# A change to a kernel

A Trainium2 kernel in raw Bass. Each change is traced through the code before it is run; then its result is given, and at the end why.

## The inputs

From the reference program:

~~~python
D_MODEL = 1024
BATCH = 1
SEQ = 512
DEPTH = 2
N_MIXERS = 2
HEAD_DIM = 64
V_DIM = 2 * HEAD_DIM
N_HEADS = D_MODEL // V_DIM
QK_WIDTH = N_HEADS * 2 * HEAD_DIM
V_WIDTH = N_HEADS * V_DIM
ROT_DIM = HEAD_DIM // 4
ROPE_THETA = 500000.0
Q_BLOCK = 128
CONV_WIDTH = 3
CONV_DIM = D_MODEL
D_FF = 4 * D_MODEL
EPS = 1e-6
N_ATTN = (DEPTH + 1) // 2
N_CONV = DEPTH // 2
N_A_LAYERS = DEPTH // 2
N_B_LAYERS = DEPTH - N_A_LAYERS
DN_ALPHA = (2 * DEPTH) ** 0.25
DN_BETA = (8 * DEPTH) ** -0.25
SSD_EXPAND = 2
SSD_D_INNER = SSD_EXPAND * D_MODEL
SSD_HEAD_DIM = 64
SSD_N_HEADS = SSD_D_INNER // SSD_HEAD_DIM
SSD_N_GROUPS = 8
SSD_HEADS_PER_GROUP = SSD_N_HEADS // SSD_N_GROUPS
SSD_D_STATE = 128
SSD_CONV = 4
SSD_CHUNK = 128
SSD_GN = SSD_N_GROUPS * SSD_D_STATE
SSD_CONV_DIM = SSD_D_INNER + 2 * SSD_GN
SSD_IN_DIM = 2 * SSD_D_INNER + 2 * SSD_GN + SSD_N_HEADS
SSD_DT_MIN = 0.001
SSD_DT_MAX = 0.1
MLA_N_HEADS = D_MODEL // 128
MLA_Q_RANK = 384
MLA_KV_RANK = 256
MLA_NOPE = 128
def setup_inputs(seed=0):
    out = dict(first_inputs(seed))
    for name, value in second_inputs(seed + 1).items():
        if name != "x":
            out[name + "_2"] = value
    return out
def setup_inputs(seed=0):
    import zlib
    import numpy as np
    out = dict(_drawn_inputs(seed))
    spreads = {}
    factors = {'attn_lambda_q2': 8.0,
     'norm_mlp_post': 3.092,
     'ssd_conv_b_2': 8.0,
     'ssd_D_2': 8.0,
     'ssd_norm_g_2': 8.0,
     'kv_norm_g_2': 8.0,
     'kv_up_k_2': 3.083,
     'q_down_proj_2': 2.676,
     'q_norm_g_2': 8.0,
     'q_up_proj_2': 2.731,
     'ffn_conv_b_2': 6.678}
    for name, (base, spread) in spreads.items():
        noise = np.random.default_rng([zlib.crc32(name.encode()), seed]).standard_normal(out[name].shape)
        drawn = base * np.exp(spread * noise) if base else spread * noise
        out[name] = __import__('jax').numpy.asarray(drawn.astype(out[name].dtype))
    for name, factor in factors.items():
        out[name] = (out[name] * factor).astype(out[name].dtype)
    return out
~~~

## The kernel

This version passes the check below. Parts that the changes do not touch are left out, as marked.

~~~python
import math
from contextlib import ExitStack, contextmanager
import numpy as np
import concourse.bass as bass
from concourse import mybir
F32 = mybir.dt.float32
F32R = mybir.dt.float32r
I32 = mybir.dt.int32
ACT = mybir.ActivationFunctionType
ALU = mybir.AluOpType
AX_X = mybir.AxisListType.X
P = 128
T = 512
TB = T // P
D = 1024
DT_ = D // P
HEADS = 8
NEG = -float(2 ** 100)
SEED = 8
# ... lines 20 to 26 left out
EPS = 1e-6
# ... lines 28 to 37 left out
FFN_HALVES = (10, 12)
MLA_NOPE, MLA_ROPE = 128, 64
# ... lines 40 to 62 left out
    def __init__(self, name, iters, slabs, ring):
        self.name, self.iters, self.slabs, self.ring = name, iters, slabs, ring
        self.first = None
# ... lines 66 to 70 left out
class Slab:
    def __init__(self, slot, k, width, source, use, freed):
        self.slot, self.k, self.width, self.source, self.use, self.freed = slot, k, width, source, use, freed
def loop(eng, n, start=0):
    return range(start, n)
SECTIONS = ("attention", "mlp 0", "conv", "mlp 1", "ssd", "ffn 0", "mla", "ffn 1")
def program(nc, a, out, sections=SECTIONS):
    ctx = ExitStack()
    V, NV = vector_columns()
    C, NC = constant_columns()
    def sb(name, shape, dt=F32):
        return ctx.enter_context(nc.sbuf_tensor(name, shape, dt))
    xT = sb("xT", [P, DT_, T])
    acc = sb("acc", [P, DT_, T])
# ... lines 85 to 88 left out
    hh = sb("hh", [P, DT_, T], F32R)
    hl = sb("hl", [P, DT_, T], F32R)
    bh = sb("bh", [P, 16, T], F32R)
    bl = sb("bl", [P, 16, T], F32R)
    vec = sb("vec", [P, NV])
# ... lines 94 to 96 left out
    positions = sb("positions", [64, T], I32)
    tmp = sb("tmp", [P, 6, T])
    cb = sb("cb", [P, 3, T])
# ... lines 100 to 103 left out
    ps = ctx.enter_context(nc.psum_tensor("ps", [P, 8, T], F32))
    ident, ones = con[:, C["ident"]:C["ident"] + P], con[:, C["ones"]:C["ones"] + P]
# ... lines 106 to 108 left out
    stat4, rstd4, half4 = sm[:, 0:4], sm[:, 4:8], sm[:, 8:12]
# ... lines 110 to 113 left out
    gather, gather2 = cb[:, 2, :], cb[:, 1, :]
    r_two, r_four, r_sum = fac[:, 0:4], fac[:, 4:8], fac[:, 8:12]
    lam2 = sm[:, 61:63]
    half_mean, shift_left, shift_sq, shift_scaled = (ln[:, 4 * k:4 * k + 4] for k in range(4))
    def new(name):
        return ctx.enter_context(nc.semaphore(name))
    class s:
# ... lines 121 to 125 left out
        sq_sum = new("sq_sum")
# ... lines 127 to 133 left out
        cross_stat = new("cross_stat")
        cross_var = new("cross_var")
        cross_rstd = new("cross_rstd")
        cross_bc = new("cross_bc")
        acc_sq = new("acc_sq")
        half_sum = new("half_sum")
# ... lines 140 to 146 stand in the diff
        var_done = new("var_done")
        rstd_done = new("rstd_done")
        diag_done = new("diag_done")
# ... lines 150 to 156 stand in the diff
        out_done = new("out_done")
        squared = new("squared")
# ... lines 159 to 167 left out
        conv_u = new("conv_u")
        conv_factor = new("conv_factor")
        b_scaled = new("b_scaled")
# ... lines 171 to 177 stand in the diff
        raw_done = new("raw_done")
        rot_done = new("rot_done")
        rope_done = new("rope_done")
        q_zero = new("q_zero")
        qk_hi = new("qk_hi")
        qk_lo = new("qk_lo")
        vt_done = new("vt_done")
        v_hi = new("v_hi")
        v_lo = new("v_lo")
# ... lines 187 to 271 left out
    def v(name, j=0):
        if isinstance(j, int):
            return vec[:, V[name] + j:V[name] + j + 1]
        return vec[:, bass.ds(j + V[name], 1)]
# ... lines 276 to 285 left out
    def stage(name, iters, slabs, ring=RING):
        stream.append(Stage(name, iters, slabs, ring))
        return stream[-1]
    def square_stage(name, w, m_tiles, per, kparts, col0=0, krow0=0):
        slabs = []
# ... lines 291 to 297 left out
    for section in sections:
# ... lines 299 to 308 left out
        elif section.startswith("mlp"):
            layer = int(section[-1])
# ... lines 311 to 314 left out
        elif section.startswith("ffn"):
            layer = int(section[-1])
# ... lines 317 to 351 left out
    slabs = []
    last_in, uses = [None] * RING, [0] * RING
    tables_read = None
    for st in stream:
        st.first = len(slabs)
        if st.name == "ssd out":
            tables_read = st.first
        for i in range(st.iters):
            for k, width, source in st.slabs:
                slot = min(range(st.ring), key=lambda x: -1 if last_in[x] is None else last_in[x])
                freed = last_in[slot]
                if slot == TABLES and tables_read is not None:
                    freed, tables_read = max(freed, tables_read), None
# ... lines 365 to 372 stand in the diff
                         slab.source).then_inc(s.landed[slab.slot], 16)
    class Split:
        def __init__(self):
            self.hi_next = self.lo_next = 0
        def hi(self, act, end):
            while self.hi_next < min(end, len(slabs)):
                slab = slabs[self.hi_next]
                act.wait_ge(s.landed[slab.slot], 16 * slab.use + 16)
                w = slice(0, slab.k * slab.width)
                act.activation(wh[:, slab.slot, w], stg[:, slab.slot, w], ACT.Copy).then_inc(s.hi_done, 1)
                self.hi_next += 1
        def lo(self, pool, end):
            while self.lo_next < min(end, len(slabs)):
                slab = slabs[self.lo_next]
                pool.wait_ge(s.hi_done, self.lo_next + 1)
                w = slice(0, slab.k * slab.width)
                pool.tensor_tensor(wl[:, slab.slot, w], stg[:, slab.slot, w], wh[:, slab.slot, w].bitcast(F32),
                                   ALU.subtract).then_inc(s.lo_done, 1)
                self.lo_next += 1
    split = Split()
# ... lines 393 to 400 left out
    def wait_product(eng, st, pos, i):
        eng.wait_ge(s.multiplied, st.at(pos, i) + 1)
# ... lines 403 to 406 left out
    def multiply(pe, st, pos, i, po, xh, xl, x0, col0=0, m=P, first=True, last=True, signal=True, ready=None):
        slab = slabs[st.at(pos, i)]
# ... lines 409 to 418 left out
    def multiply_together(pe, st, parts, i, h):
# ... lines 420 to 431 left out
    def tally(name, n):
        tallies[name] = tallies.get(name, 0) + n
        return tallies[name] - n
    class Dense:
        def __init__(self, st, xh, xl, parts, ready, kind, gather=None, from_parts=False, tail=0):
# ... lines 437 to 551 left out
            def low(n):
                lo_after(pool, self.st, (n % self.tiles + 1) * self.parts - 1, n // self.tiles)
# ... lines 554 to 602 left out
        def gpsimd(self, pool):
            if self.shift:
                return self.shifted_gpsimd(pool)
            lo_stage(pool, self.st)
# ... lines 607 to 620 left out
        def tensor(self, pe):
            for i in loop(pe, self.st.iters, int(self.norm)):
                for t in range(4):
                    pe.wait_ge(s.bank_free, 4 * i + (SEED + self.before + t - 3))
                    multiply(pe, self.st, t, i, ps[:, t, :], hh, hl, 0)
                    if self.norm and (i, t) == (3, 1):
                        self.h.stat(pe)
# ... lines 628 to 653 left out
        def gpsimd(self, pool):
            if self.norm:
                for j in range(DT_):
                    lo_after(pool, self.st, j % 4, 1 + j // 4)
                    self.h.add_up(pool, j)
            lo_stage(pool, self.st)
# ... lines 660 to 664 left out
    class Reduction:
# ... lines 666 to 668 left out
        def __init__(self, n, width, eps, bank, bank_in=7):
# ... lines 670 to 678 left out
        def square(self, act, j, src):
            act.wait_ge(s.stat_used, SEED + self.s0 + j - 1)
            act.activation(tmp[:, 4 + j % 2, :], src, ACT.Square).then_inc(s.stat_in, 1)
        def stat(self, pe, j):
            pe.wait_ge(s.stat_in, self.q0 + j + 1)
            src = tmp[:, 4 + j % 2, :]
            for b in range(TB):
                end = pe.matmul(ps[:, 7, b:b + 1], src[:, b * P:(b + 1) * P], ones[:, 0:1],
                                start=j == 0 and b == 0, stop=j == self.n - 1, skip_group_check=True)
            end.then_inc(s.stat_used, 1)
# ... lines 689 to 699 left out
        def tensor(self, pe):
            for j in range(self.n):
                self.stat(pe, j)
            self.spread(pe)
        def spread(self, pe):
            pe.wait_ge(s.diag_done, self.r + 1)
            pe.matmul(ps[:, self.bank, :], ones, diag[:], start=True, stop=True).then_inc(s.bc_done, 1)
# ... lines 707 to 717 left out
        def gpsimd(self, pool):
            pool.wait_ge(s.var_done, self.r + 1)
            pool.tensor_tensor(rstd4, stat4, half4, ALU.pow).then_inc(s.rstd_done, 1)
        def ready(self, eng):
            eng.wait_ge(s.bc_done, self.r + 1)
    class Deferred:
        def __init__(self, gain, layer):
            self.gain, self.layer = gain, layer
            self.h = tally("h", 2 * DT_)
            self.p0, self.a0 = tally("pre_sq", DT_), tally("pre_sum", DT_)
            self.s0 = tally("pre_stat", 1)
            self.f = tally("factor", 2)
        def square(self, act, j):
            if j > 1:
                act.wait_ge(s.pre_sum, self.a0 + j - 1)
            act.activation(tmp[:, 4 + j % 2, :], xT[:, j, :], ACT.Square).then_inc(s.pre_sq, 1)
        def add_up(self, pool, j):
            pool.wait_ge(s.pre_sq, self.p0 + j + 1)
            if j == 0:
                pool.tensor_copy(gather, tmp[:, 4, :]).then_inc(s.pre_sum, 1)
            else:
                pool.wait_ge(s.pre_sum, self.a0 + j)
                pool.tensor_tensor(gather, gather, tmp[:, 4 + j % 2, :], ALU.add).then_inc(s.pre_sum, 1)
        def stat(self, pe):
            pe.wait_ge(s.pre_sum, self.a0 + DT_)
            for b in range(TB):
                end = pe.matmul(ps[:, 7, b:b + 1], gather[:, b * P:(b + 1) * P], ones[:, 0:1],
                                start=b == 0, stop=True, skip_group_check=True)
            end.then_inc(s.pre_stat, 1)
        def vector(self, dve):
            dve.wait_ge(s.pre_stat, self.s0 + 1)
            dve.tensor_scalar(r_two, ps[:, 7, 0:4], 1.0 / D, EPS, ALU.mult, ALU.add).then_inc(s.factor_done, 1)
            dve.wait_ge(s.factor_done, self.f + 1)
            dve.scalar_tensor_tensor(r_four, r_two, EPS, r_two, ALU.mult, ALU.mult).then_inc(s.factor_done, 1)
        def wait_factor(self, eng):
            eng.wait_ge(s.factor_done, self.f + 2)
        def ready(self, pe, k):
            pe.wait_ge(s.h_lo, self.h + k + 1)
    class DeferredSpread:
        def __init__(self, gain, layer):
            self.gain, self.layer = gain, layer
            self.red = Reduction(2 * DT_, D, EPS, 7, bank_in=5)
            self.h = tally("h", 2 * DT_)
        def ready(self, pe, k):
            pe.wait_ge(s.h_lo, self.h + k + 1)
    class Plain:
        gain = None
        def __init__(self):
            self.h = tally("h", 2 * DT_)
# ... lines 767 to 801 stand in the diff
        STAT, SPREAD = (5, 9)
        def __init__(self, gain, layer, dense, then):
            self.gain, self.layer, self.dense, self.then = gain, layer, dense, then
# ... lines 805 to 815 left out
            self.m0, self.e0 = tally("tail_mm", d.tail), tally("tail_acc", n)
# ... lines 817 to 821 left out
        def tail_products(self, pe, half):
            d = self.dense
            st, cols = d.st, half_columns(half)
            for n in self.tail:
# ... lines 826 to 829 left out
                for q in range(d.parts):
                    pos = t * d.parts + q
                    slab = slabs[st.at(pos, i)]
# ... lines 833 to 850 left out
        def head_products(self, pe, half):
# ... lines 852 to 856 left out
            for j in range(DT_):
                pe.wait_ge(s.h_lo, self.then.h + half * DT_ + j + 1)
                for k, po in parts:
                    slab = slabs[k]
# ... lines 861 to 953 left out
        def low(self, eng, half, j):
            cols = half_columns(half)
            eng.wait_ge(s.h_hi, self.then.h + half * DT_ + j + 1)
            eng.tensor_tensor(hl[:, j, cols], self.source(j)[:, cols], hh[:, j, cols].bitcast(F32),
                              ALU.subtract).then_inc(s.h_lo, 1)
# ... lines 959 to 973 left out
        def done(self, eng, j, half=1):
# ... lines 975 to 977 left out
        def __init__(self, gain, layer, dense, then, factor=None):
            super().__init__(gain, layer, dense, then())
            self.factor = factor
            self.s1, self.v1, self.b1 = tally("cross_stat", 2), tally("cross_var", 2), tally("cross_bc", 2)
            self.n = tally("norm", 2 * DT_)
        def stat(self, pe, half):
            bank = self.bank[half, DT_ - 1]
            pe.wait_ge(s.sq_sum, self.a0 + self.number(half, DT_ - 1) + 1)
            for b in (2 * half, 2 * half + 1):
                end = pe.matmul(ps[:, bank, half * T // 2 + b:half * T // 2 + b + 1], gather[:, b * P:(b + 1) * P],
                                ones[:, 0:1], start=b == 2 * half, stop=True, skip_group_check=True)
            end.then_inc(s.cross_stat, 1)
        def spread(self, pe, half):
            bank = self.bank[half, DT_ - 1]
            pe.wait_ge(s.cross_rstd, self.r0 + half + 1)
            for b in (2 * half, 2 * half + 1):
                end = pe.transpose(ps[:, bank, b * P:(b + 1) * P], rstd4[:, b:b + 1].to_broadcast([P, P]), ident)
            end.then_inc(s.cross_bc, 1)
# ... lines 996 to 1030 left out
    class LayerCrossing(Crossing):
        squares = gather2
        def __init__(self, gain, bias, layer, dense, last=False):
            super().__init__(gain, layer, dense, None if last else Plain())
            self.bias = bias
            self.s1, self.v1, self.b1 = (dense.v0[x] + 1 for x in ("cross_stat", "cross_var", "cross_bc"))
            self.n, self.l0 = tally("norm", 4 * DT_), tally("ln_small", 6)
            self.f1 = dense.f0 + dense.full
            self.h = 0 if last else self.then.h
# ... lines 1040 to 1077 left out
        def low(self, eng, half, j):
            self.done(eng, j, half)
            super().low(eng, half, j)
# ... lines 1081 to 1095 left out
        def first(self, dve, half, j):
# ... lines 1097 to 1121 left out
    class DiffAttention:
        V_, K_, A_ = 8, 10, 11
# ... lines 1124 to 1126 left out
        def __init__(self, st, h):
            self.st, self.h = st, h
        def project(self, pe, h, c):
            multiply(pe, self.st, c, h, ps[:, 5 + c, :], hh, hl, 0)
# ... lines 1131 to 1148 left out
        def values(self, pe, h):
            pe.wait_ge(s.at_lo, 3 * h + 3)
            for b in range(TB):
                for kt in range(b + 1):
                    t, off = TRI[kt]
                    w = slice(off + (b - kt) * P, off + (b - kt + 1) * P)
                    k = slice(kt * P, (kt + 1) * P)
                    end = product(pe, ps[:, 4, b * P:(b + 1) * P], bh[:, self.A_ + t, w], bl[:, self.A_ + t, w],
                                  bh[:, self.V_, k], bl[:, self.V_, k], kt == 0, kt == b)
# ... lines 1158 to 1162 left out
        def turn_v(self, pe, h):
            pe.wait_ge(s.raw_done, 3 * h + 3)
            for b in range(TB):
# ... lines 1166 to 1192 stand in the diff
            body(0, False)
            for h in loop(pe, HEADS - 1, 1):
                body(h, True)
# ... lines 1196 to 1210 left out
        def raw(self, act, h, c):
            wait_product(act, self.st, c, h)
            act.activation(tmp[:, c, :], ps[:, 5 + c, :], ACT.Copy).then_inc(s.raw_done, 1)
            hi_after(act, self.st, c, h)
        def probs_hi(self, act, h):
            for b in range(3):
                act.wait_ge(s.at_done, 3 * h + b + 1)
                act.activation(bh[:, self.A_ + b, 0:TRI_W[b]], ps[:, b, 0:TRI_W[b]], ACT.Copy).then_inc(s.at_hi, 1)
        def out_squares(self, act, h):
            act.wait_ge(s.pv_done, h + 1)
            for b in range(TB):
                act.activation(tmp[:, 5, b * P:(b + 1) * P], ps[:, 4, b * P:(b + 1) * P], ACT.Square,
                               accum_out=oss[:, b:b + 1]).then_inc(s.o_sq, 1)
        def qk_hi(self, act, h):
            act.wait_ge(s.rope_done, 6 * h + 3)
            for c in range(2):
                rows = slice(64 * c, 64 * c + 64)
                act.activation(bh[rows, self.Q_[c], :], tmp[rows, 0, :], ACT.Copy).then_inc(s.qk_hi, 1)
            act.wait_ge(s.rope_done, 6 * h + 6)
# ... lines 1230 to 1236 stand in the diff
        def scalar(self, act):
            for c in range(3):
                self.raw(act, 0, c)
            self.qk_hi(act, 0)
            self.v_hi(act, 0)
            def body(h, before):
# ... lines 1243 to 1248 stand in the diff
                self.qk_hi(act, h + 1)
                self.raw(act, h + 1, 2)
                self.out_squares(act, h)
                self.v_hi(act, h + 1)
# ... lines 1253 to 1282 left out
        def probs_lo(self, dve, h):
            for b in range(3):
                dve.wait_ge(s.at_hi, 3 * h + b + 1)
                w = slice(0, TRI_W[b])
                dve.tensor_tensor(bl[:, self.A_ + b, w], ps[:, b, w], bh[:, self.A_ + b, w].bitcast(F32),
                                  ALU.subtract).then_inc(s.at_lo, 1)
        def out_norm(self, dve, h):
            dve.wait_ge(s.o_sq, 4 * h + 4)
            dve.tensor_scalar(ovar, oss, 1.0 / P, EPS, ALU.mult, ALU.add).then_inc(s.o_var, 1)
        def rope(self, dve, h, c):
            dve.wait_ge(s.rot_done, 2 * h + c + 1)
            dve.tensor_tensor(tmp[:, 3 + c, :], ps[:, 5 + c, :], self.sin, ALU.mult).then_inc(s.rope_done, 1)
            dve.tensor_tensor(tmp[:, c, :], tmp[:, c, :], self.cos, ALU.mult).then_inc(s.rope_done, 1)
            dve.wait_ge(s.rope_done, 6 * h + 3 * c + 2)
            dve.tensor_tensor(tmp[:, c, :], tmp[:, c, :], tmp[:, 3 + c, :], ALU.add).then_inc(s.rope_done, 1)
        def out_scaled(self, dve, h):
            dve.wait_ge(s.o_rstd, h + 1)
            dve.tensor_tensor(tmp[:, 5, :].rearrange("p (b e) -> p b e", b=TB),
                              ps[:, 4, :].rearrange("p (b e) -> p b e", b=TB),
                              orstd.rearrange("p (b a) -> p b a", a=1).to_broadcast([P, TB, P]),
                              ALU.mult).then_inc(s.o_norm, 1)
        def qk_lo(self, dve, h):
            for c in range(2):
                rows = slice(64 * c, 64 * c + 64)
                dve.wait_ge(s.qk_hi, 3 * h + c + 1)
                dve.tensor_tensor(bl[rows, self.Q_[c], :], tmp[rows, 0, :], bh[rows, self.Q_[c], :].bitcast(F32),
                                  ALU.subtract).then_inc(s.qk_lo, 1)
            dve.wait_ge(s.qk_hi, 3 * h + 3)
# ... lines 1311 to 1319 stand in the diff
                                     ALU.mult, ALU.subtract).then_inc(s.ot_lo, 1)
        def vector(self, dve):
            self.rope(dve, 0, 0)
            self.rope(dve, 0, 1)
            self.qk_lo(dve, 0)
            self.v_low(dve, 0)
            def body(h, before):
# ... lines 1327 to 1332 left out
                self.qk_lo(dve, h + 1)
# ... lines 1334 to 1341 left out
            self.probs_lo(dve, HEADS - 1)
            self.out_norm(dve, HEADS - 1)
# ... lines 1344 to 1349 stand in the diff
                    lo_after(pool, self.st, 2, h + 1)
                pool.wait_ge(s.o_var, h + 1)
                pool.tensor_tensor(orstd, ovar, half4, ALU.pow).then_inc(s.o_rstd, 1)
        def ready(self, pe, k):
            pe.wait_ge(s.ot_lo, SEED + k + 1)
    class ShortConv:
        r, r_squared = cb[:, 0, :], cb[:, 1, :]
        def __init__(self, st, h):
            self.st, self.h = st, h
            self.hid = hidden_before[0]
            hidden_before[0] += DT_
# ... lines 1361 to 1375 left out
        def scalar(self, act):
            for i in loop(act, 4):
                for u in range(2):
                    if i == 0 and u == 0:
                        self.h.red.ready(act)
                        act.activation(self.r, ps[:, 7, :], ACT.Copy).then_inc(s.conv_factor, 1)
                        act.activation(self.r_squared, ps[:, 7, :], ACT.Square).then_inc(s.conv_factor, 1)
                    act.wait_ge(s.conv_u, 2 * i + (SEED + u + 1))
                    act.activation(tmp[:, 3 * u + 2, :], tmp[:, 3 * u + 1, :], ACT.Copy,
                                   scale=v("conv_w", 16 + 2 * i + u)).then_inc(s.conv_scaled, 1)
# ... lines 1386 to 1415 left out
        def gpsimd(self, pool):
            self.h.red.gpsimd(pool)
            lo_stage(pool, self.st)
    class GatedUp:
        def __init__(self, st, layer, tile0, h):
            self.fresh = tile0 == 0
            self.st, self.w0, self.b0, self.h = st, layer * 3 * 2 * FFN_T + tile0, layer * 2 * FFN_T + tile0, h
            self.before = tally("ffn_bank", 4 * st.iters)
            self.n = tally("ffn_tiles", 2 * st.iters)
            self.hid = hidden_before[0]
            hidden_before[0] += 2 * st.iters
# ... lines 1427 to 1432 left out
        def tensor(self, pe):
            for i in loop(pe, self.st.iters, int(self.fresh)):
                for t in range(4):
                    pe.wait_ge(s.conv_read, 4 * i + (SEED + self.before + t - 3))
                    multiply(pe, self.st, t, i, ps[:, t, :], hh, hl, 0)
        def scalar(self, act):
            for i in loop(act, self.st.iters):
                for u in range(2):
                    act.wait_ge(s.hid_lo, 2 * i + (self.hid + u - 1))
                    for n in range(2):
                        wait_product(act, self.st, 2 * u + n, i)
                        act.activation(tmp[:, 3 * u + n, :], ps[:, 2 * u + n, :], ACT.Identity,
                                       bias=v("ffn_b", 2 * i + (self.b0 + n * FFN_T + u)),
                                       scale=self.taps(n, 2, i, u)).then_inc(s.ffn_scaled, 1)
# ... lines 1447 to 1470 left out
        def gpsimd(self, pool):
            lo_stage(pool, self.st)
    class Latents:
# ... lines 1474 to 1476 left out
        def __init__(self, st, h):
            self.st, self.h = st, h
            self.kv = Reduction(2, KV_RANK, EPS, 6)
            self.q = Reduction(3, Q_RANK, EPS, 6)
# ... lines 1481 to 1490 left out
        def scalar(self, act):
# ... lines 1492 to 1499 left out
            for j in range(3):
                act.wait_ge(s.kvq_copied, 4 + j)
                self.q.square(act, j, acc[:, 3 + j, :])
            wait_product(act, self.st, 5, 0)
            for n, (t, put) in enumerate(zip(self.TILES, self.PUT)):
                act.wait_ge(s.kvq_norm, n + 1)
                act.activation(hh[:, put, :], acc[:, t, :], ACT.Copy).then_inc(s.kvq_hi, 1)
            act.activation(hh[64:P, 5, :], acc[64:P, 3, :], ACT.Copy, scale=0.0).then_inc(s.kr_zero, 1)
            act.activation(hl[64:P, 5, :], acc[64:P, 3, :], ACT.Copy, scale=0.0).then_inc(s.kr_zero, 1)
            act.wait_ge(s.kr_done, 3)
            act.activation(hh[0:64, 5, :], acc[0:64, 2, :], ACT.Copy).then_inc(s.kvq_hi, 1)
            hi_after(act, self.st, 5, 0)
        def vector(self, dve):
            n = [0]
            def link(instruction):
                n[0] += 1
# ... lines 1516 to 1521 stand in the diff
                r = tmp[0:64, 2 + fn, :]
                link(dve.tensor_scalar(k, ang, 1.0 / (2 * math.pi), 0.25 * fn, ALU.mult, ALU.add))
                link(dve.tensor_scalar(k, k, ROUND, ROUND, ALU.add, ALU.subtract))
# ... lines 1525 to 1549 left out
            for n, (t, put) in enumerate(zip(self.TILES, self.PUT)):
                dve.wait_ge(s.kvq_hi, n + 1)
                dve.tensor_tensor(hl[:, put, :], acc[:, t, :], hh[:, put, :].bitcast(F32),
                                  ALU.subtract).then_inc(s.kvq_lo, 1)
# ... lines 1554 to 1556 left out
        def gpsimd(self, pool):
            split.lo(pool, self.st.end)
            self.kv.gpsimd(pool)
            self.q.gpsimd(pool)
            lo_stage(pool, self.st)
    class LatentAttention:
        QN, QR, KN, V_, A_ = 8, 9, 10, 11, 12
# ... lines 1564 to 1566 left out
        scale = (MLA_NOPE + MLA_ROPE) ** -0.5
        def __init__(self, st):
            self.st = st
# ... lines 1570 to 1572 left out
        def project_kv(self, pe, h):
            multiply(pe, self.st, 1, h, ps[:, 6, :], hh, hl, 0)
            slab = slabs[self.st.at(2, h)]
# ... lines 1576 to 1701 left out
        def low(self, dve, h, n, t, src, rows=P):
            dve.wait_ge(s.m_hi, 3 * h + n + 1)
            dve.tensor_tensor(bl[0:rows, t, :], src, bh[0:rows, t, :].bitcast(F32), ALU.subtract).then_inc(s.m_lo, 1)
# ... lines 1705 to 1746 left out
        def gpsimd(self, pool):
            lo_stage(pool, self.st)
        def ready(self, pe, k):
            pe.wait_ge(s.m_out_lo, SEED + k + 1)
# ... lines 1751 to 1755 left out
        def __init__(self, st, ssd):
            self.st, self.ssd = st, ssd
        def tensor(self, pe):
            pass
# ... lines 1760 to 1771 left out
        def scalar(self, act):
            hi_after(act, self.st, 0, 0)
            act.activation(exp_a, v("A_log")[0:SSD_H], ACT.Exp).then_inc(s.dt_exp, 1)
            act.wait_ge(s.dt_done, 2)
            act.activation(acc[0:SSD_H, 1, :], acc[0:SSD_H, 1, :], ACT.Exp, scale=-1.0).then_inc(s.dt_exp, 1)
# ... lines 1777 to 1815 left out
        def gpsimd(self, pool):
            lo_stage(pool, self.st)
    class Ssd:
# ... lines 1819 to 1824 left out
        def __init__(self, st, half, steps, before):
            self.before = before
            self.st, self.g0, self.i0, self.steps = st, GROUPS // 2 * half, half, steps
        def project(self, pe, i, pos):
            j = i + self.g0
            if pos in (1, 2):
                pe.wait_ge(s.z_silu, 2 * j + (SEED + pos - 2))
            else:
                pe.wait_ge(s.sc_conv, 4 * j + (SEED + max(0, pos - 2)))
            multiply(pe, self.st, pos, i - self.i0, ps[:, pos % 3, :], hh, hl, 0)
# ... lines 1835 to 2161 left out
        def gpsimd(self, pool):
            if self.i0 == 0:
                lo_after(pool, self.st, 5, 0)
            for i in range(4):
# ... lines 2166 to 2169 left out
                pool.tensor_tensor(orstd, ovar, half4, ALU.pow).then_inc(s.y_rstd, 1)
                if ahead:
                    lo_after(pool, self.st, 5, i + 1 - self.i0)
# ... lines 2173 to 2198 stand in the diff
                dve.wait_ge(s.lam_sum, 2 * n + 1)
                dve.reduce_sum(lam2[:, n:n + 1], tmp[:, 2 * n, 0:64], axis=AX_X).then_inc(s.lam_sum, 1)
            dve.tensor_scalar(vec[:, V["ssd_w"]:V["ssd_b"] + 32], vec[:, V["ssd_w"]:V["ssd_b"] + 32], 0.5, None,
                              ALU.mult).then_inc(s.lam_done, 1)
            dve.tensor_scalar(subg, v("subln"), 1.0 - LAMBDA_INIT, None, ALU.mult).then_inc(s.lam_done, 1)
            dve.wait_ge(s.lam_exp, 1)
# ... lines 2205 to 2229 stand in the diff
        def sync(self, sp):
            for half in range(2):
                cols = half_columns(half)
                for j in range(DT_):
# ... lines 2234 to 2244 stand in the diff
        def next_input(following=following):
            if following.startswith("mlp"):
                return Deferred("mlp_pre", int(following[-1]))
            if following == "conv":
# ... lines 2249 to 2255 stand in the diff
            x, h = crossing.done, crossing.then
        elif section == "conv":
            hid = hidden_before[0]
            crossing.next = add(ShortConv(st_conv, h))
            d = add(Dense(st_cout, bh, bl, 1, hidden_ready(hid), "copy", "squares", tail=2))
            crossing = add(SquareCrossing("mix_post", 1, d, next_input))
            x, h = crossing.done, crossing.then
        elif section.startswith("mlp"):
            layer = int(section[-1])
            norm = h
            for half in range(2):
                up, down = st_mlp[layer, half]
                hid = hidden_before[0]
                first = add(Up(up, h, norm=half == 0))
# ... lines 2270 to 2275 left out
        elif section.startswith("ffn"):
            layer = int(section[-1])
            for half in range(2):
                up, down = st_ffn[layer, half]
                hid = hidden_before[0]
                first = add(GatedUp(up, layer, half * FFN_HALVES[0], h))
# ... lines 2282 to 2287 left out
        elif section == "mla":
            crossing.next = add(Latents(st_lat, h))
            lat = add(LatentAttention(st_mla))
            d = add(Dense(st_mo, bh, bl, 1, lat.ready, "residual", "sums", tail=2))
            h = crossing = add(LayerCrossing("ln_mix_g", "ln_mix_b", 1, d))
            x = h.done
        elif section == "ssd":
            sizes = add(StepSizes(st_dt, st_ssd[0][0]))
            crossing.next = sizes
            for half in range(2):
                ssd = add(Ssd(st_ssd[half][0], half, sizes, d))
                kind = ("residual", None, True) if half == 0 else ("add", "sums", False, 2)
                d = add(Dense(st_ssd[half][1], bh, bl, 1, ssd.ready, *kind))
            h = crossing = add(LayerCrossing("ln_mix_g", "ln_mix_b", 0, d))
            x = h.done
    steps.append(Finish(x))
    with nc.Block() as block:
# ... lines 2305 to 2311 stand in the diff
            for sem in (s.sq_sum, s.bank_free, s.conv_read, s.acc_done, s.stat_used, s.squared, s.ot_lo, s.m_out_lo, s.sc_conv, s.z_silu, s.w_lo, s.decay_done,
                        s.y_copied, s.y_lo, s.y_stat, s.c_copied, s.conv_u, s.gated):
                pool.sem_inc(sem, SEED)
            for step in steps[:-1]:
                step.gpsimd(pool)
        @block.scalar
        def _(act):
            for step in steps[:-1]:
                step.scalar(act)
        @block.vector
        def _(dve):
            for step in steps[:-1]:
# ... lines 2324 to 2416 left out
~~~

## The check

Each version is built for the chip and then run in the instruction-level simulator with its race detector on. The run must end, and the outputs must be finite and agree with the reference within bounds. A version can fail by a data race, a semaphore race, a deadlock, NaN or inf, wrong values, a read of memory that it has not written, or a refusal by the build. The simulator fills memory that was never written with NaN and refuses most reads of bytes that still belong to an earlier tile. The race detector takes semaphore waits and drains, with what follows from them, as order. Queue order serves between TensorE's matmuls and transposes, except in the row-tile case below; on another engine it does not order a compute instruction's write after an earlier compute instruction's read, whatever the distance. It also counts as data races, when nothing orders them, two engines on one PSUM bank and 32-partition quadrant, reads included; two matmuls from different row tiles of one tiling mode into one bank and quadrant; and two Pool instructions in which different Q7 cores both read or both write the same 16 partitions, the cores being counted from each operand's start partition. A wait on an engine's compute instruction covers its earlier compute instructions. Most reads of SBUF or PSUM bytes last written under another tensor's name are refused, padding included.

## Change 1, to the kernel above

~~~diff
--- before.py
+++ after.py
@@ -140,7 +140,8 @@
         factor_done = new("factor_done")
         bank_free = new("bank_free")
         const_in = new("const_in")
-        x_in = new("x_in")
+        x_in = [new(f"x_in{k}") for k in range(2)]
+        vec_in = new("vec_in")
         const_r = new("const_r")
         stat_in = new("stat_in")
         stat_used = new("stat_used")
@@ -150,7 +151,6 @@
         bc_done = new("bc_done")
         normed = new("normed")
         x_new = new("x_new")
-        h_new = new("h_new")
         h_hi = new("h_hi")
         h_lo = new("h_lo")
         acc_done = new("acc_done")
@@ -171,7 +171,6 @@
         conv_scaled = new("conv_scaled")
         conv_tap = new("conv_tap")
         gated = new("gated")
-        lam_in = new("lam_in")
         lam_sum = new("lam_sum")
         lam_exp = new("lam_exp")
         lam_done = new("lam_done")
@@ -365,8 +364,8 @@
                 slabs.append(Slab(slot, k, width, source(i), uses[slot], freed))
                 last_in[slot] = len(slabs) - 1
                 uses[slot] += 1
-    def load_slabs(sp):
-        for slab in slabs:
+    def load_slabs(sp, first, end):
+        for slab in slabs[first:end]:
             if slab.freed is not None:
                 sp.wait_ge(s.multiplied, slab.freed + 1)
             sp.dma_start(stg[:, slab.slot, 0:slab.k * slab.width].rearrange("p (k c) -> p k c", k=slab.k),
@@ -767,35 +766,62 @@
         def ready(self, pe, k):
             pe.wait_ge(s.h_lo, self.h + k + 1)
     class PreNorm:
-        def __init__(self, gain, layer, waits):
-            self.gain, self.layer, self.waits = gain, layer, waits
-            self.red = Reduction(DT_, D, EPS, 4)
-            self.h, self.new = tally("h", DT_), tally("h_new", DT_)
+        BANK = 4
+        def __init__(self, gain, layer):
+            self.gain, self.layer = gain, layer
+            self.h = tally("h", DT_)
+            self.g0, self.sq0 = tally("sq_sum", DT_ + 1), tally("acc_sq", DT_)
+            self.v0 = {x: tally(x, 1) for x in ("cross_stat", "cross_var", "cross_rstd", "cross_bc")}
+        def g(self, j):
+            return v(self.gain, self.layer * DT_ + j)
         def scalar(self, act):
+            split.hi(act, 1)
+            act.wait_ge(s.vec_in, 16)
             for j in range(DT_):
-                self.waits(act, j)
-                self.red.square(act, j, xT[:, j, :])
+                x_loaded(act, j)
+                act.activation(hh[:, j, :], xT[:, j, :], ACT.Copy, scale=self.g(j)).then_inc(s.h_hi, 1)
+                if j % 4 == 3:
+                    split.hi(act, 2 + j // 4)
             for j in range(DT_):
-                act.wait_ge(s.h_new, self.new + j + 1)
-                act.activation(hh[:, j, :], acc[:, j, :], ACT.Copy).then_inc(s.h_hi, 1)
+                act.wait_ge(s.sq_sum, SEED + self.g0 + j)
+                act.activation(tmp[:, 4 + j % 2, :], xT[:, j, :], ACT.Square).then_inc(s.acc_sq, 1)
+        def vector(self, dve):
+            dve.memset(gather, EPS * D / P).then_inc(s.sq_sum, 1)
+            dve.wait_ge(s.vec_in, 16)
+            for j in range(DT_):
+                dve.wait_ge(s.h_hi, self.h + j + 1)
+                dve.scalar_tensor_tensor(hl[:, j, :], xT[:, j, :], self.g(j), hh[:, j, :].bitcast(F32), ALU.mult,
+                                         ALU.subtract).then_inc(s.h_lo, 1)
+            for j in range(DT_):
+                dve.wait_ge(s.acc_sq, self.sq0 + j + 1)
+                dve.wait_ge(s.sq_sum, SEED + self.g0 + j + 1)
+                dve.tensor_tensor(gather, gather, tmp[:, 4 + j % 2, :], ALU.add).then_inc(s.sq_sum, 1)
+        def stat(self, pe):
+            pe.wait_ge(s.const_r, 2)
+            pe.wait_ge(s.sq_sum, SEED + self.g0 + DT_ + 1)
+            for b in range(TB):
+                end = pe.matmul(ps[:, self.BANK, b:b + 1], gather[:, b * P:(b + 1) * P], ones[:, 0:1], start=b == 0,
+                                stop=True, skip_group_check=True)
+            end.then_inc(s.cross_stat, 1)
+        def variance(self, dve):
+            dve.wait_ge(s.cross_stat, self.v0["cross_stat"] + 1)
+            dve.tensor_scalar(stat4, ps[:, self.BANK, 0:4], 1.0 / D, None, ALU.mult).then_inc(s.cross_var, 1)
+        def spread(self, pe):
+            pe.wait_ge(s.cross_rstd, self.v0["cross_rstd"] + 1)
+            for b in range(TB):
+                end = pe.transpose(ps[:, self.BANK, b * P:(b + 1) * P], rstd4[:, b:b + 1].to_broadcast([P, P]), ident)
+            end.then_inc(s.cross_bc, 1)
+        def tables(self, dve):
+            dve.wait_ge(s.cross_bc, self.v0["cross_bc"] + 1)
+            for t in range(2):
+                dve.tensor_tensor(cb[:, t, :], cb[:, t, :], ps[:, self.BANK, :], ALU.mult).then_inc(s.lam_done, 1)
+            dve.wait_ge(s.lam_done, 5)
         def tensor(self, pe):
-            self.red.tensor(pe)
-        def vector(self, dve):
-            self.red.vector(dve)
-            self.red.ready(dve)
-            def low(j):
-                dve.wait_ge(s.h_hi, self.h + j + 1)
-                dve.tensor_tensor(hl[:, j, :], acc[:, j, :], hh[:, j, :].bitcast(F32),
-                                  ALU.subtract).then_inc(s.h_lo, 1)
-            for j in range(DT_):
-                self.waits(dve, j)
-                dve.scalar_tensor_tensor(acc[:, j, :], xT[:, j, :], v(self.gain, self.layer * DT_ + j),
-                                         ps[:, 4, :], ALU.mult, ALU.mult).then_inc(s.h_new, 1)
-                if j > 0:
-                    low(j - 1)
-            low(DT_ - 1)
+            pass
         def gpsimd(self, pool):
-            self.red.gpsimd(pool)
+            split.lo(pool, 3)
+            pool.wait_ge(s.cross_var, self.v0["cross_var"] + 1)
+            pool.tensor_tensor(rstd4, stat4, half4, ALU.pow).then_inc(s.cross_rstd, 1)
         def ready(self, pe, k):
             pe.wait_ge(s.h_lo, self.h + k + 1)
     class Crossing:
@@ -1166,27 +1192,35 @@
                 end = pe.transpose(ps[:, 7, b * P:(b + 1) * P], tmp[:, 2, b * P:(b + 1) * P], ident)
             end.then_inc(s.vt_done, 1)
         def out_transposed(self, pe, h, v_head):
-            pe.wait_ge(s.v_lo, v_head + 1)
+            pe.wait_ge(s.v_lo, TB * v_head + TB)
             pe.wait_ge(s.o_norm, h + 1)
             for b in range(TB):
                 end = pe.transpose(ps[:, 7, b * P:(b + 1) * P], tmp[:, 5, b * P:(b + 1) * P], ident)
             end.then_inc(s.ot_done, 1)
         def tensor(self, pe):
-            multiply_together(pe, self.st, [(c, ps[:, 5 + c, :]) for c in range(3)], 0, self.h)
+            for c in range(3):
+                multiply(pe, self.st, c, 0, ps[:, 5 + c, :], hh, hl, 0,
+                         ready=(lambda j: self.h.ready(pe, j), None,
+                                lambda j: self.h.stat(pe) if j == 5 else None)[c])
             self.turn(pe, 0)
             self.turn_v(pe, 0)
+            self.h.spread(pe)
+            for c in range(2):
+                pe.wait_ge(s.rope_done, 3 * c + 1)
+                self.project(pe, 1, c)
+            pe.wait_ge(s.lam_done, 3)
             def body(h, before):
                 self.scores(pe, h)
                 if before:
                     self.out_transposed(pe, h - 1, h)
-                self.project(pe, h + 1, 0)
-                self.project(pe, h + 1, 1)
+                    self.project(pe, h + 1, 0)
+                    self.project(pe, h + 1, 1)
                 self.probs_turned(pe, h)
                 self.turn(pe, h + 1)
                 if before:
                     pe.wait_ge(s.ot_lo, h + SEED)
                 else:
-                    pe.wait_ge(s.v_lo, 1)
+                    pe.wait_ge(s.v_lo, TB)
                 self.project(pe, h + 1, 2)
                 self.values(pe, h)
                 self.turn_v(pe, h + 1)
@@ -1230,7 +1264,10 @@
             act.activation(bh[:, self.K_, :], tmp[:, 1, :], ACT.Copy).then_inc(s.qk_hi, 1)
         def v_hi(self, act, h):
             act.wait_ge(s.vt_done, h + 1)
-            act.activation(bh[:, self.V_, :], ps[:, 7, :], ACT.Copy).then_inc(s.v_hi, 1)
+            act.wait_ge(s.cross_rstd, 1)
+            for b in range(TB):
+                k = slice(b * P, (b + 1) * P)
+                act.activation(bh[:, self.V_, k], ps[:, 7, k], ACT.Copy, scale=rstd4[:, b:b + 1]).then_inc(s.v_hi, 1)
         def out_hi(self, act, h):
             act.wait_ge(s.ot_done, h + 1)
             act.activation(tile(bh, h), ps[:, 7, :], ACT.Copy, scale=subg).then_inc(s.ot_hi, 1)
@@ -1243,6 +1280,8 @@
                 self.exps(act, h)
                 if before:
                     self.out_hi(act, h - 1)
+                else:
+                    act.wait_ge(s.qk_lo, 3)
                 self.raw(act, h + 1, 0)
                 self.raw(act, h + 1, 1)
                 self.probs_hi(act, h)
@@ -1311,9 +1350,11 @@
             dve.tensor_tensor(bl[:, self.K_, :], tmp[:, 1, :], bh[:, self.K_, :].bitcast(F32),
                               ALU.subtract).then_inc(s.qk_lo, 1)
         def v_low(self, dve, h):
-            dve.wait_ge(s.v_hi, h + 1)
-            dve.tensor_tensor(bl[:, self.V_, :], ps[:, 7, :], bh[:, self.V_, :].bitcast(F32),
-                              ALU.subtract).then_inc(s.v_lo, 1)
+            dve.wait_ge(s.v_hi, TB * h + TB)
+            for b in range(TB):
+                k = slice(b * P, (b + 1) * P)
+                dve.scalar_tensor_tensor(bl[:, self.V_, k], ps[:, 7, k], rstd4[:, b:b + 1],
+                                         bh[:, self.V_, k].bitcast(F32), ALU.mult, ALU.subtract).then_inc(s.v_lo, 1)
         def out_lo(self, dve, h):
             dve.wait_ge(s.ot_hi, h + 1)
             dve.scalar_tensor_tensor(tile(bl, h), ps[:, 7, :], subg, tile(bh, h).bitcast(F32),
@@ -1344,6 +1385,8 @@
             self.out_scaled(dve, HEADS - 1)
             self.out_lo(dve, HEADS - 1)
         def gpsimd(self, pool):
+            split.lo(pool, 5)
+            pool.wait_ge(s.qk_lo, 3)
             lo_after(pool, self.st, 2, 0)
             for h in loop(pool, HEADS):
                 if h < HEADS - 1:
@@ -1516,6 +1559,7 @@
                 instruction.then_inc(s.ang_done, 1)
                 dve.wait_ge(s.ang_done, n[0])
             ang, k = tmp[0:64, 0, :], tmp[0:64, 1, :]
+            dve.wait_ge(s.const_in, 9 * 16)
             link(dve.tensor_copy(ang, positions[:]))
             link(dve.tensor_scalar(ang, ang, v("inv_freq")[0:64], None, ALU.mult))
             for fn in range(2):
@@ -2173,26 +2217,39 @@
         def ready(self, pe, k):
             pe.wait_ge(s.y_lo, SEED + 2 * self.g0 + k + 1)
     class Start:
+        def __init__(self, norm):
+            self.norm = norm
         def sync(self, sp):
-            for j in range(0, DT_, 4):
-                sp.dma_start(xT[:, j:j + 4, :], a["xT"][j * P:(j + 4) * P, :].rearrange("(k p) t -> p k t", p=P))\
-                    .then_inc(s.x_in, 16)
+            def x_pair(k):
+                sp.dma_start(xT[:, 2 * k:2 * k + 2, :],
+                             a["xT"][2 * k * P:(2 * k + 2) * P, :].rearrange("(k p) t -> p k t", p=P))\
+                    .then_inc(s.x_in[k // 2], 16)
+            load_slabs(sp, 0, 1)
+            sp.dma_start(vec[:], a["vecs"]).then_inc(s.vec_in, 16)
+            x_pair(0)
+            x_pair(1)
+            load_slabs(sp, 1, 2)
+            x_pair(2)
+            x_pair(3)
+            load_slabs(sp, 2, 3)
             sp.dma_start(con[:], a["consts"][:, 0:C["mask"]]).then_inc(s.const_in, 16)
-            sp.dma_start(vec[:], a["vecs"]).then_inc(s.const_in, 16)
             sp.dma_start(acc[:, 0:2, :].rearrange("p a t -> p (a t)")[:, 0:P + HPG * P],
                          a["consts"][:, C["mask"]:C["cos"]]).then_inc(s.const_in, 16)
             sp.dma_start(cb[:, 0:2, :].rearrange("p a t -> p (a t)"),
                          a["consts"][:, C["cos"]:C["cos"] + 2 * T]).then_inc(s.const_in, 16)
             sp.dma_start(gmask[:], a["consts"][:, C["gmask"]:C["gmask"] + GROUPS]).then_inc(s.const_in, 16)
-            sp.dma_start(positions[:], a["positions_2"].to_broadcast([64, T])).then_inc(s.const_in, 16)
             for n, x in enumerate(("attn_lambda_q1", "attn_lambda_k1", "attn_lambda_q2", "attn_lambda_k2")):
                 sp.dma_start(tmp[:, n, 0:64], a[x].to_broadcast([P, 64])).then_inc(s.const_in, 16)
+            load_slabs(sp, 3, 5)
+            sp.dma_start(positions[:], a["positions_2"].to_broadcast([64, T])).then_inc(s.const_in, 16)
         def vector(self, dve):
-            dve.memset(half4, -0.5).then_inc(s.lam_in, 1)
-            dve.wait_ge(s.const_in, 10 * 16)
+            dve.memset(half4, -0.5)
+            self.norm.vector(dve)
+            dve.wait_ge(s.const_in, 8 * 16)
             dve.tensor_copy(ident_r, ident).then_inc(s.const_r, 1)
             dve.tensor_copy(cr[:, P:], acc[:, 0:2, :].rearrange("p a t -> p (a t)")[:, 0:P + HPG * P])\
                 .then_inc(s.const_r, 1)
+            self.norm.variance(dve)
             for n in range(2):
                 dve.tensor_tensor(tmp[:, 2 * n, 0:64], tmp[:, 2 * n, 0:64], tmp[:, 2 * n + 1, 0:64],
                                   ALU.mult).then_inc(s.lam_sum, 1)
@@ -2205,25 +2262,25 @@
             dve.scalar_tensor_tensor(lam, lam2[:, 1:2], -LAMBDA_INIT, lam2[:, 0:1],
                                      ALU.add, ALU.subtract).then_inc(s.lam_done, 1)
             dve.wait_ge(s.lam_done, 3)
+            self.norm.tables(dve)
         def scalar(self, act):
-            act.wait_ge(s.lam_sum, 4)
-            act.activation(lam2, lam2, ACT.Exp).then_inc(s.lam_exp, 1)
-            act.wait_ge(s.x_in, 32)
+            self.norm.scalar(act)
             for c in range(2):
                 other = slice(64 - 64 * c, 128 - 64 * c)
                 act.activation(bh[other, DiffAttention.Q_[c], :], xT[other, 0, :], ACT.Copy,
                                scale=0.0).then_inc(s.q_zero, 1)
                 act.activation(bl[other, DiffAttention.Q_[c], :], xT[other, 0, :], ACT.Copy,
                                scale=0.0).then_inc(s.q_zero, 1)
+            act.wait_ge(s.lam_sum, 4)
+            act.activation(lam2, lam2, ACT.Exp).then_inc(s.lam_exp, 1)
             split.hi(act, lead(stream[0]))
         def tensor(self, pe):
-            pe.wait_ge(s.const_r, 2)
-            pe.wait_ge(s.lam_done, 3)
+            pass
         def gpsimd(self, pool):
-            pool.wait_ge(s.lam_in, 1)
+            self.norm.gpsimd(pool)
             split.lo(pool, lead(stream[0]))
     def x_loaded(eng, j):
-        eng.wait_ge(s.x_in, 32)
+        eng.wait_ge(s.x_in[j // 4], 32)
     class Finish:
         def __init__(self, waits):
             self.waits = waits
@@ -2234,11 +2291,11 @@
                     self.waits(sp, j, half)
                     sp.dma_start(out[j * P:(j + 1) * P, cols], xT[:, j, cols]).then_inc(s.out_done, 16)
             sp.wait_ge(s.out_done, 16 * 2 * DT_)
-    steps = [Start()]
+    steps = []
     def add(step):
         steps.append(step)
         return step
-    x, h, d = x_loaded, None, None
+    x, h, d = None, None, None
     for n, section in enumerate(sections):
         last = n == len(sections) - 1
         following = "" if last else sections[n + 1]
@@ -2249,7 +2306,8 @@
                 return DeferredSpread("mix_pre", 1)
             return Plain() if following == "ssd" else None
         if section == "attention":
-            h = add(PreNorm("mix_pre", 0, x))
+            h = PreNorm("mix_pre", 0)
+            add(Start(h))
             att = add(DiffAttention(st_att, h))
             d = add(Dense(st_o, bh, bl, 1, att.ready, "copy", "squares", tail=2))
             crossing = add(SquareCrossing("mix_post", 0, d, next_input))
@@ -2305,7 +2363,7 @@
         @block.sync
         def _(sp):
             steps[0].sync(sp)
-            load_slabs(sp)
+            load_slabs(sp, 5, len(slabs))
             steps[-1].sync(sp)
         @block.gpsimd
         def _(pool):
~~~

### Trace

1. The hunks, in order:
- Semaphores: `x_in` becomes two, `vec_in` is new, `h_new` and `lam_in` go.
- `load_slabs` takes a range.
- `PreNorm`: `hh`/`hl` now hold gain times x. The squares go through `tmp[:, 4:6]` into `gather` (`cb[:, 2]`), the statistic into PSUM bank 4, and rstd is folded into `cb[:, 0:2]`.
- `DiffAttention.tensor`: stat and spread are placed among the products, and head 1's first two projections move earlier.
- `v_hi`/`v_low`: four pieces per head, scaled by `rstd4`; the waits become multiples of `TB`.
- `scalar` and `gpsimd` of attention: new waits on `qk_lo` 3.
- `Latents.vector`: waits `const_in` 144.
- `Start`: DMAs reordered, `positions` issued last, and the vector wait is `const_in` 128.
- The steps list and the sync block follow.

2. `x_in`. Pairs 0 and 1 increment `x_in[0]`, pairs 2 and 3 increment `x_in[1]`, 16 each. `x_loaded(act, j)` waits 32 on `x_in[j // 4]`, the full count of each. For j = 0, 3, 7 the wait covers both transfers that could meet it. DVE reads `xT[:, j]` after `h_hi` j+1, which follows Act's wait. Closed.

3. `vec` has one DMA and its own semaphore; Act and DVE each wait 16 before `self.g(j)`. `half4` loses `lam_in`; does Pool's `pow` read it unordered? Pool waits `cross_var`, incremented by a later DVE instruction than the memset, and a wait on an instruction covers its earlier ones. Closed.

4. The `gather` chain. `sq_sum` is seeded with 8. The memset makes 9; add j waits 8+j+1 and makes it 10+j. Square 0 waits 8, which needs the seed, and writes a fresh `tmp[:, 4]`. Square 2 waits 10, that is add 0, which read `tmp[:, 4]`. Square 7 waits 15, add 5. `stat` waits 17, all eight adds. The memset value `EPS * D / P` summed over 128 partitions is `EPS * D`, and 1/D leaves EPS. Sound.

5. Could stat and spread deadlock? PE's c = 2 product needs slabs 0 to 2 split: Act does `split.hi` 1, 2, 3 and Pool `split.lo(pool, 3)` before its `cross_var` wait. At j = 5, `stat` waits `const_r` 2, which DVE gives after `norm.vector`. `variance` follows, then Pool's `pow`. Act's raw copies need `lam_sum` 4, produced by DVE after `variance`, then PE's turns, then `spread`, then `tables`, then rope. No cycle shows.

6. Bank 4: `tables` reads it on DVE, and `values(0)` writes it after `at_lo` 3, an increment by a later DVE instruction. `lam_done` goes 3, then 5 after the two multiplies; all five come from DVE. Closed.

7. Values. Scaling cos and sin by the token's rstd scales both rope terms, so q and k are normalised. V is turned, tokens on partitions, so block b takes `rstd4[:, b:b+1]`, matching the statistic's column b. `v_low` has one PSUM input, a legal form. Its `rstd4` is ordered through `v_hi`, which Act issues after `cross_rstd` 1. `v_hi` reaches 4h+4, and the waits use `TB * h + TB`. These agree.

8. Early projection. PE waits `rope_done` 1 for c = 0 and 4 for c = 1, each being the DVE instruction that reads bank 5+c. The raw copies finished before, since PE waited on them for the turns. Act's later `raw(act, 1, 0)` writes `tmp[:, 0]`; `act.wait_ge(s.qk_lo, 3)` orders it after DVE's readers. This place holds.

9. `const_in`. Increments: `con`, the mask part of `acc`, `cb[:, 0:2]`, `gmask`, and four lambdas make 8 transfers, 128 in all. Then
`load_slabs(sp, 3, 5)` and `sp.dma_start(positions[:], ...).then_inc(s.const_in, 16)` make a ninth. DVE runs `dve.wait_ge(s.const_in, 8 * 16)`. Can the ninth meet part of that wait?
The Trainium skill's DMA page says that completion is not FIFO per issuing engine, and that two DMAs in flight on one semaphore let a wait pass before the earlier has landed. So the count 128 may be, say, 112 from seven transfers plus 16 from `positions`, with a lambda or the mask still in flight.

10. Does anything hold `positions` back until DVE has passed 128? The only SP waits between are in `load_slabs(sp, 3, 5)`: `sp.wait_ge(s.multiplied, slab.freed + 1)` when a slot is reused. The ring size is in left-out lines. If slots 3 and 4 are fresh there is no wait. With a ring of 4, slab 4 waits `multiplied` 1; with 3, slabs 3 and 4 wait 1 and 2. Those are the c = 0 and c = 1 products, whose readiness is `h_lo` or nothing; `const_r` enters only in the c = 2 product. Only a ring of 2 would tie slab 4 to slab 2 and so to `const_r`; the early split of three slabs makes that unlikely. So on the likely rings nothing orders the ninth increment after the wait. The old code waited `10 * 16`, the whole total, and had no such opening.

11. `Latents` waits 144, the whole count, before reading `positions`. That one is sound.

12. Weighing: the arithmetic, banks and seeded counts hold. The fault met first is DVE's wait for 128 on `const_in`, which the unordered `positions` increments can satisfy in place of one of the eight. The forecast is a semaphore race reported at this wait; the remaining doubt is the unprinted ring size.

Verdict before the run: it fails with a semaphore race (chance of passing: 27 in 100).

### Result

The version failed with a semaphore race.

~~~text
SemaphoreRace: DVE (I-6254) waits for semaphore $126 const_in >= 128, which can be met by SP (I-61) (incremented it to 16), SP (I-62) (incremented it to 32), SP (I-63) (incremented it to 48), SP (I-64) (incremented it to 64), SP (I-65) (incremented it to 80), SP (I-66) (incremented it to 96), SP (I-67) (incremented it to 112), SP (I-68) (incremented it to 128) and also by SP (I-62) (incremented it to 32), SP (I-63) (incremented it to 48), SP (I-64) (incremented it to 64), SP (I-65) (incremented it to 80), SP (I-66) (incremented it to 96), SP (I-67) (incremented it to 112), SP (I-68) (incremented it to 128), SP (I-71) (incremented it to 144): on hardware the wait may pass after either.
~~~

## Trying a fix

Step 9 found it: DVE I-6254 waits `const_in` 128 for SP I-61 to I-68, while I-71, the `positions` transfer, can stand in for I-61. `out_done` is idle until `Finish` and can carry it. Square 0's 8 on `sq_sum` likewise leaves the unordered memset increment uncounted; 9 counts it.

~~~diff
--- before.py
+++ after.py
@@ -784,5 +784,5 @@
                     split.hi(act, 2 + j // 4)
             for j in range(DT_):
-                act.wait_ge(s.sq_sum, SEED + self.g0 + j)
+                act.wait_ge(s.sq_sum, SEED + self.g0 + max(j, 1))
                 act.activation(tmp[:, 4 + j % 2, :], xT[:, j, :], ACT.Square).then_inc(s.acc_sq, 1)
         def vector(self, dve):
@@ -1560,5 +1560,5 @@
                 dve.wait_ge(s.ang_done, n[0])
             ang, k = tmp[0:64, 0, :], tmp[0:64, 1, :]
-            dve.wait_ge(s.const_in, 9 * 16)
+            dve.wait_ge(s.out_done, 16)
             link(dve.tensor_copy(ang, positions[:]))
             link(dve.tensor_scalar(ang, ang, v("inv_freq")[0:64], None, ALU.mult))
@@ -2242,5 +2242,5 @@
                 sp.dma_start(tmp[:, n, 0:64], a[x].to_broadcast([P, 64])).then_inc(s.const_in, 16)
             load_slabs(sp, 3, 5)
-            sp.dma_start(positions[:], a["positions_2"].to_broadcast([64, T])).then_inc(s.const_in, 16)
+            sp.dma_start(positions[:], a["positions_2"].to_broadcast([64, T])).then_inc(s.out_done, 16)
         def vector(self, dve):
             dve.memset(half4, -0.5)
@@ -2291,5 +2291,5 @@
                     self.waits(sp, j, half)
                     sp.dma_start(out[j * P:(j + 1) * P, cols], xT[:, j, cols]).then_inc(s.out_done, 16)
-            sp.wait_ge(s.out_done, 16 * 2 * DT_)
+            sp.wait_ge(s.out_done, 16 * 2 * DT_ + 16)
     steps = []
     def add(step):
~~~

Only eight transfers now raise `const_in`, to 128. `Latents` waits for 16 on `out_done`; the output transfers follow results that depend on `Latents`, so their increments are ordered after that wait. `Finish` waits for 272, the sixteen outputs plus `positions`. Square 0 waits 9, from the seed and the memset, neither depending on Act. No semaphore is added. The risk is a left-out use of `out_done` or a second, hidden fault. Chance of passing: 83 in 100.

The patched version passed the check.

The run bears out that the race came from `positions` sharing the count of the eight transfers: with its increments elsewhere, none is left uncounted by the wait for 128. A separate count is one cure and not the only one. The version was not run on a chip. The patch cures the fault and keeps the change's DMA order and early slabs. That `out_done` is idle until `Finish`, and that the outputs depend on `Latents`, rest partly on left-out lines. The semaphore now serves two purposes. The `max(j, 1)` hunk was not tested alone, so its need is not proven; it makes square 0 wait for the memset.

## Why change 1 failed

The rule comes from the message: a wait is a race when an increment it did not count can help to meet it. An increment that the wait did not count is safe when it is ordered after the wait or after the increments counted. The Trainium skill's DMA page agrees that completion is not FIFO per issuing engine, and it reports stale reads from shared counts on trn2, so this wait could let stale data through on a chip. The first kernel was protected by waiting for the whole total, `10 * 16`.

The trace in hindsight. The forecast was right. Step 9 decided it: eight transfers make 128, the ninth makes 144, and the wait stops at 128. Its example of late data was a lambda or the mask, while the message leaves out the first transfer; the mechanism is the same. Step 10 worked the cases of the left-out ring size, and the report shows that nothing ordered the ninth increment after the wait. Step 4 called the `gather` chain sound without placing the memset's increment against square 0's wait for 8. The report named only `const_in`, and the patched version changed that wait as well. The `const_in` count of step 9 and the whole-count wait of step 11 hold.

To carry over. When a change moves one DMA out of a group but leaves it on the group's semaphore, and lowers the wait to the remaining count, check that the moved DMA's increments are ordered after that wait or after the increments that the wait counts. If they are ordered after neither, they can stand in for a transfer that has not landed.
